# A change to a kernel

A Trainium2 kernel in raw Bass. Each change is traced through the code before it is run; then its result is given, and at the end why.

## The inputs

From the reference program:

~~~python
D_MODEL = 2048
BATCH = 1
SEQ = 512
DEPTH = 1
DEC_BATCH = 8
DEC_SEQ = 1
PAST_LEN = 1024
PAGE_SIZE = 128
MIX_WIDTH = D_MODEL
HEAD_DIM = 128
SB_HEADS = (MIX_WIDTH // 2) // HEAD_DIM
CM_DIM = 128
CM_HEADS = (MIX_WIDTH - SB_HEADS * HEAD_DIM) // CM_DIM
SB_W = SB_HEADS * HEAD_DIM
CM_W = CM_HEADS * CM_DIM
IN_W = 3 * SB_W + 2 * CM_W
CHUNK = 128
Q_BLOCK = 128
D_FF = ((8 * D_MODEL // 3 + 255) // 256) * 256
PLE_DIM = 256
EPS = 1e-6
SB_SCALE = 1.0 / math.sqrt(HEAD_DIM)
SB_BIAS_MIN = 2.0
SB_BIAS_MAX = 8.0
kernel_name = "hymba_stickbreak_chunkmlp_decode_step"
_drawn_inputs = setup_inputs
def setup_inputs(seed: int = 0) -> dict:
    key = jax.random.key(seed)
    ks = jax.random.split(key, 32)
    n_pages = PAST_LEN // PAGE_SIZE
    n_used = DEC_BATCH * n_pages
    n_phys = n_used + max(1, n_used // 4)
    def nrm(k, shape, s):
        return jax.random.normal(k, shape, jnp.float32) * s
    def gain(k, shape):
        return 1.0 + 0.1 * jax.random.normal(k, shape, jnp.float32)
    page_table = jax.random.permutation(ks[4], n_phys)[:n_used].reshape(DEC_BATCH, n_pages).astype(jnp.int32)
    sb_bias = (-jnp.linspace(SB_BIAS_MIN, SB_BIAS_MAX, SB_HEADS, dtype=jnp.float32)[None, :]
               + nrm(ks[25], (DEPTH, SB_HEADS), 0.1))
    return {
        "x_prompt": nrm(ks[0], (BATCH, SEQ, D_MODEL), 1.0),
        "x_sample": nrm(ks[1], (DEC_BATCH, DEC_SEQ, D_MODEL), 1.0),
        "cache_k": nrm(ks[2], (DEPTH, n_phys, PAGE_SIZE, SB_HEADS, HEAD_DIM), 1.0),
        "cache_v": nrm(ks[3], (DEPTH, n_phys, PAGE_SIZE, SB_HEADS, HEAD_DIM), 1.0),
        "page_table": page_table,
        "p_prompt": nrm(ks[5], (DEPTH, BATCH, SEQ, PLE_DIM), 1.0),
        "p_sample": nrm(ks[6], (DEPTH, DEC_BATCH, DEC_SEQ, PLE_DIM), 1.0),
        "g_mix": gain(ks[7], (DEPTH, D_MODEL)),
        "w_in": nrm(ks[8], (DEPTH, D_MODEL, IN_W), D_MODEL ** -0.5),
        "g_q": gain(ks[9], (DEPTH, HEAD_DIM)),
        "g_k": gain(ks[10], (DEPTH, HEAD_DIM)),
        "sb_bias": sb_bias,
        "sgu_ln_g": gain(ks[11], (DEPTH, CM_HEADS, CM_DIM)),
        "sgu_ln_b": nrm(ks[12], (DEPTH, CM_HEADS, CM_DIM), 0.02),
        "w_s": nrm(ks[13], (DEPTH, CM_HEADS, CHUNK, CHUNK), CHUNK ** -0.5),
        "b_s": gain(ks[14], (DEPTH, CM_HEADS, CHUNK)),
        "g_out_sb": gain(ks[15], (DEPTH, SB_W)),
        "g_out_cm": gain(ks[16], (DEPTH, CM_W)),
        "w_out": nrm(ks[17], (DEPTH, MIX_WIDTH, D_MODEL), MIX_WIDTH ** -0.5),
        "g_ffn": gain(ks[18], (DEPTH, D_MODEL)),
        "w_gate": nrm(ks[19], (DEPTH, D_MODEL, D_FF), D_MODEL ** -0.5),
        "w_up": nrm(ks[20], (DEPTH, D_MODEL, D_FF), D_MODEL ** -0.5),
        "w_down": nrm(ks[21], (DEPTH, D_FF, D_MODEL), D_FF ** -0.5),
        "g_ple": gain(ks[22], (DEPTH, D_MODEL)),
        "w_ple_gate": nrm(ks[23], (DEPTH, D_MODEL, D_MODEL), D_MODEL ** -0.5),
        "w_ple_proj": nrm(ks[24], (DEPTH, PLE_DIM, D_MODEL), PLE_DIM ** -0.5),
    }
def setup_inputs(seed=0):
    import zlib
    import numpy as np
    out = dict(_drawn_inputs(seed))
    spreads = {}
    factors = {'sgu_ln_b': 2.908, 'g_ple': 4.359}
    for name, (base, spread) in spreads.items():
        noise = np.random.default_rng([zlib.crc32(name.encode()), seed]).standard_normal(out[name].shape)
        drawn = base * np.exp(spread * noise) if base else spread * noise
        out[name] = __import__('jax').numpy.asarray(drawn.astype(out[name].dtype))
    for name, factor in factors.items():
        out[name] = (out[name] * factor).astype(out[name].dtype)
    return out
~~~

## The kernel

This version passes the check below. Parts that the changes do not touch are left out, as marked.

~~~python
from collections import defaultdict, deque, namedtuple
from contextlib import ExitStack
import concourse.bass as bass
from concourse import mybir
F32 = mybir.dt.float32
F32R = mybir.dt.float32r
I32 = mybir.dt.int32
ALU = mybir.AluOpType
ACT = mybir.ActivationFunctionType
AXIS = mybir.AxisListType
P = 128
D_MODEL = 2048
PROMPT = 512
SAMPLES = 8
TOK = PROMPT + SAMPLES
HALF = TOK // 2
HEADS = 8
PAGES = 8
N_PHYS = 80
D_FF = 5632
EPS = 1e-6
SCALE = float(P) ** -0.5
KT = D_MODEL // P
# ... lines 24 to 26 left out
U_MLP = HEADS
U_KV = U_MLP + 2 * HEADS
U_OUT = U_KV + 2 * HEADS
U_OUT_SB = U_OUT + 8
U_FFN = U_OUT_SB + 8
U_LOOP = U_FFN + 2 * FFN_GROUP
CHUNK_UNITS = 3 * FFN_GROUP
# ... lines 34 to 39 left out
GROUPS = KT // 2
# ... lines 41 to 48 left out
DOWN_COPIES = 5
PROJ_JOBS = 4
UNIT_JOBS = 7
DOWN_JOBS = 4 * UNIT_JOBS
CHUNK_COPIES = 4 * DOWN_COPIES
# ... lines 54 to 72 left out
    slot, kind, value = FREE.popleft()
# ... lines 74 to 81 left out
    for unit, half in ((a, 0), (b, 0), (b, 1), (a, 1)):
# ... lines 83 to 106 left out
    items, end, sums, pairs = [], KT, 0, 0
    for c in range(FFN_CHUNKS):
        unit = U_LOOP + CHUNK_UNITS * (c - 1) if c else U_FFN
# ... lines 110 to 126 left out
def tiles_before(u):
    if u <= U_OUT:
        return u
    if u <= U_FFN:
        return T_OUT + 2 * (u - U_OUT)
    return T_FFN + u - U_FFN
X_PIECES = [0, 2, 4, 6, 8, 12, 16]
X_SQUARES = KT
# ... lines 135 to 137 left out
RING = 2
# ... lines 139 to 143 left out
N_PAGES = SAMPLES * PAGES
K_MOST = 4
def k_period(j):
    return K_PERIOD + j // K_PER[0] if j < K_WIDE else U_KV + (j - K_WIDE) // K_PER[1]
# ... lines 148 to 242 stand in the diff
def k_pages(period):
    return [j for j in range(N_PAGES) if k_period(j) == period]
# ... lines 245 to 251 left out
def build(nc, w_units, x_t, p_t, cache_k, cache_v, page_table, g_mix, g_out, g_ffn, g_ple, g_q, g_k,
# ... lines 253 to 257 left out
    with ExitStack() as ctx:
        def sb(name, shape, dt=F32, where=ctx):
            return where.enter_context(nc.sbuf_tensor(name, shape, dt))
        def sem(name):
            return ctx.enter_context(nc.semaphore(name))
# ... lines 263 to 279 left out
        with ExitStack() as early:
# ... lines 281 to 286 left out
            with ExitStack() as before_keep:
                k_third = sb("k_third", [P, HEADS * P], where=before_keep)
# ... lines 289 to 295 stand in the diff
            chunk_v = sb("chunk_v", [P, HEADS, SAMPLES], where=early)
        with ExitStack() as ffn:
# ... lines 298 to 302 left out
        with ExitStack() as early:
            q = sb("q", [P, HEADS, TOK], where=early)
            o_cm = sb("o_cm", [P, HEADS, TOK], where=early)
# ... lines 306 to 315 left out
        ones_r = sb("ones_r", [P, P], F32R)
        ones = ones_r[:, :].bitcast(F32)
# ... lines 318 to 321 left out
        gain_ple = sb("gain_ple", [P, KT])
# ... lines 323 to 328 stand in the diff
            later_r = sb("later_r", [P, P], F32R, where=mixer)
            later = later_r[:, :].bitcast(F32)
            causal = sb("causal", [P, P], where=mixer)
            ident = sb("ident", [P, P], where=mixer)
# ... lines 333 to 340 left out
            a_s = sb("a_s", [P, 3, PAGES * HEADS], where=mixer)
# ... lines 342 to 356 left out
            part = sb("part", [P, 4, HALF], where=ffn)
# ... lines 358 to 369 left out
        out_ps = ctx.enter_context(nc.psum_tensor("out_ps", [P, 4, 512], F32))
        pair_ps = ctx.enter_context(nc.psum_tensor("pair_ps", [P, 2, 512], F32))
        tok_mix = ctx.enter_context(nc.psum_tensor("tok_mix", [P, 2, 512], F32))
        tok_ps, mix_ps = tok_mix[:, 0, :], tok_mix[:, 1, :]
        def tile_ps(t):
            return out_ps[:, 2 * (t % 2):2 * (t % 2) + 2, 0:HALF]
        def k_slot(j):
# ... lines 377 to 389 stand in the diff
            return w_raw[:, slot // 2, slot % 2 * 2 * SUB:(slot % 2 + 1) * 2 * SUB]
# ... lines 391 to 418 left out
        DOWN_BANKS = (bank_x, bank_z, bank_v, bank_x, bank_z, bank_y, bank_v)
# ... lines 420 to 429 left out
        gain_in = sem("gain_in")
# ... lines 431 to 437 stand in the diff
        p_in = sem("p_in")
# ... lines 439 to 447 left out
        chunk_out = sem("chunk_out")
# ... lines 449 to 454 stand in the diff
        root_done = sem("root_done")
# ... lines 456 to 459 left out
        a_s_done = sem("a_s_done")
# ... lines 461 to 473 left out
        x_lo_done = sem("x_lo_done")
        sum_done = sem("sum_done")
        out_read = sem("out_read")
# ... lines 477 to 505 left out
        first_hi_done = sem("first_hi_done")
# ... lines 507 to 517 stand in the diff
        sb_sum_done = sem("sb_sum_done")
        out_done = sem("out_done")
        ended = sem("ended")
        x_sum_ready = sem("x_sum_ready")
        ms_ready = sem("ms_ready")
# ... lines 523 to 543 left out
        def _(sp):
# ... lines 545 to 588 left out
            for u in range(U_FFN):
# ... lines 590 to 599 left out
                if U_KV + 2 <= u <= U_OUT and u % 2 == 0:
# ... lines 601 to 603 left out
                    sp.wait_ge(out_read, U_KV + 2 * i + 2)
# ... lines 605 to 607 left out
                    sp.dma_start(chunk_v_t, chunk_v[:, :, :]).then_inc(chunk_out, 16)
# ... lines 609 to 617 stand in the diff
                    sp.wait_ge(sb_sum_done, 1)
# ... lines 619 to 628 left out
            def load(i):
# ... lines 630 to 683 left out
        def _(pool):
            steps = [0]
            def chained(ins):
                steps[0] += 1
                ins.then_inc(pool_step, 1)
                pool.wait_ge(pool_step, steps[0])
# ... lines 690 to 697 stand in the diff
                                       base=0, pattern=[[1, P]], channel_multiplier=-1))
            chained(pool.affine_select(out=ident[:, :], in_=ones[:, :], compare_op=ALU.is_equal,
# ... lines 700 to 702 left out
            pool.affine_select(out=w_mix[:, :, :], in_=w_mix[:, :, :], compare_op=ALU.is_ge, fill=0.0,
                               base=0, pattern=[[0, HEADS], [1, P]], channel_multiplier=-1)\
# ... lines 705 to 735 stand in the diff
            pool.wait_ge(table_in, 16)
            pool.wait_ge(x_lo_done, KT)
# ... lines 738 to 754 stand in the diff
            while n > SAMPLES:
                n //= 2
                chained(pool.tensor_tensor(y[:, 0, 0:n], y[:, 0, 0:n], y[:, 0, n:2 * n], ALU.add))
            pool.tensor_tensor(sb_r[:, PROMPT:TOK], sb_r[:, PROMPT:TOK], y[:, 0, 0:n], ALU.add).then_inc(sb_sum_done, 1)
            def sum_squares(n, k, square):
                pool.wait_ge(sq_done, X_SQUARES + 3 * HEADS + n * KT + k + 1)
                if k:
                    ins = pool.tensor_tensor(h_sum[:, :], h_sum[:, :], square, ALU.add)
                else:
                    ins = pool.tensor_copy(h_sum[:, :], square)
                ins.then_inc(h_sum_done, 1)
# ... lines 766 to 803 left out
        def _(act):
# ... lines 805 to 807 left out
            def chained(ins):
                steps[0] += 1
                ins.then_inc(act_step, 1)
                act.wait_ge(act_step, steps[0])
# ... lines 812 to 828 left out
            def rstd(n):
                act.wait_ge(ms_ready, n + 1)
                act.activation(halves(sq[:, :]), pair, ACT.Ln, bias=eps[:, 0:1], scale=1.0 / P)\
                    .then_inc(ln_done, 1)
                act.wait_ge(ln_done, n + 1)
                act.activation(sq[:, :], sq[:, :], ACT.Exp, scale=-0.5).then_inc(rstd_done, 1)
            def square_head(n, src):
# ... lines 836 to 841 stand in the diff
                    act.wait_ge(av_ready, i)
                chained(act.activation(z[:, 0:1024], pair_flat, ACT.Identity, bias=bias[:, i:i + 1],
                                       scale=SCALE))
                act.activation(z[:, 1024:CELLS], mix_ps[:, 0:CELLS - 1024], ACT.Identity,
                               bias=bias[:, i:i + 1], scale=SCALE).then_inc(z_done, 1)
            def take_turned(u):
                act.wait_ge(turned, turns.index(u) + 1)
# ... lines 849 to 853 left out
            def take_attention(i):
                act.wait_ge(av_ready, i + 1)
                act.activation(q[:, i, 0:PROMPT], tok_ps[:, :], ACT.Copy).then_inc(tok_read, 1)
            def soften(jobs):
# ... lines 858 to 861 left out
                for l, _, done in jobs:
                    act.activation(l, l, ACT.Ln, bias=one[:, 0:1]).then_inc(done, 1)
            def weights_of_sample(u):
                if u - 1 in SUM_END:
# ... lines 866 to 885 stand in the diff
                act.wait_ge(z_s_done, SUM_END.index(u) + 1)
                return [(soft_s[:, :], z_s[:, :], soft_s_done)]
            def square_residual(k):
                act.wait_ge(h_final, k + 1)
                act.activation(f[:, k, :], h[:, k, :], ACT.Square).then_inc(sq_done, 1)
            def weigh_residual(k):
# ... lines 892 to 895 left out
                act.activation(f[:, k, :], h[:, k, :], ACT.Copy, scale=gain_ffn[:, k:k + 1]).then_inc(f_done, 1)
# ... lines 897 to 923 left out
            for u in range(1, U_FFN):
# ... lines 925 to 933 left out
                elif u <= U_KV and u % 2 == 1:
# ... lines 935 to 940 left out
                    split_w(u + 1)
# ... lines 942 to 954 stand in the diff
# ... lines 955 to 960 left out
                elif u < U_OUT and u % 2 == 1:
                    i = (u - U_KV - 1) // 2
                    split_w(u + 1)
# ... lines 964 to 978 stand in the diff
                    i = (u - U_KV - 2) // 2
                    if u == U_OUT:
                        act.wait_ge(out_done, U_OUT)
# ... lines 982 to 989 left out
# ... lines 990 to 996 stand in the diff
# ... lines 997 to 999 left out
                else:
# ... lines 1001 to 1008 stand in the diff
# ... lines 1009 to 1012 left out
                if u == U_OUT_SB + 2:
                    act.wait_ge(p_in, 16)
                    act.wait_ge(v_out, 16 * HEADS)
                    for k in range(2):
                        act.activation(p_hi[:, k, :], p_raw[:, k, :], ACT.Copy).then_inc(p_hi_done, 1)
# ... lines 1018 to 1020 left out
                if u == SB_ROOT:
# ... lines 1022 to 1028 stand in the diff
            def take_proj(n):
# ... lines 1030 to 1032 left out
                act.activation(halves(proj_stage[:, n % STAGES, :]), tile_ps(n), ACT.Copy).then_inc(proj_taken, 1)
            def high_op(i, g, src, built_at):
                act.wait_ge(op_built, built_at + g + 1)
                act.activation(ops[i][0][:, 4 * g:4 * g + 4, :], src, ACT.Copy).then_inc(op_hi_done, 1)
# ... lines 1037 to 1235 left out
        def _(dve):
            count = {}
            def chained(ins, done=vec_step):
                count[done.name] = count.get(done.name, 0) + 1
                ins.then_inc(done, 1)
                dve.wait_ge(done, count[done.name])
# ... lines 1242 to 1280 left out
            def keep_sample(b):
# ... lines 1282 to 1286 left out
                def page(x, pg):
                    return x[:, pg * HEADS:(pg + 1) * HEADS]
                chained(dve.tensor_copy(page(soft_s, PAGES - 2), page(keep_s, PAGES - 1)))
                for pg in range(PAGES - 3, -1, -1):
# ... lines 1291 to 1323 stand in the diff
                chained(dve.tensor_tensor(z_s[:, :], z_s[:, :], tok_ps[:, 0:PAGES * HEADS], ALU.subtract),
# ... lines 1325 to 1347 left out
            def out_tile(n, r):
                m = n % KT
                if n in (0, H_KEYS, H_PAGES):
                    dve.wait_ge(h_in[(0, H_KEYS, H_PAGES).index(n)], 16)
# ... lines 1352 to 1357 stand in the diff
                if k == 0:
                    dve.wait_ge(first_hi_done, 1)
                    dve.tensor_tensor(w_lo[:, 0, 0:FIRST_COLS], w_raw[:, 0, 0:FIRST_COLS], w_hi[:, 0, 0:FIRST_COLS],
                                      ALU.subtract).then_inc(first_lo_done, 1)
                if k == 1:
                    dve.wait_ge(hi_done, 1)
                    dve.tensor_tensor(w_lo[:, 0, FIRST_COLS:8 * P], w_raw[:, 0, FIRST_COLS:8 * P],
                                      w_hi[:, 0, FIRST_COLS:8 * P], ALU.subtract).then_inc(lo_done, 1)
# ... lines 1366 to 1377 left out
            for u in range(1, U_FFN):
                t = u - 1
                pages = waiting + k_pages(u)
                later_pages = [j for j in pages[1:] if j % PAGES == 0]
                n_now = min(pages.index(later_pages[0]) if later_pages else len(pages), K_MOST)
                pages, waiting = pages[:n_now], pages[n_now:]
# ... lines 1384 to 1387 left out
                if u <= U_OUT:
                    if t > U_KV and t % 2 == 1 and t > U_KV + 2:
                        dve.wait_ge(v_out, 16 * ((t - U_KV - 1) // 2))
                    take(t, y[:, t % 2, :], x_r[:, :])
# ... lines 1392 to 1397 stand in the diff
                    normalise(t, q[:, t, :], y[:, t % 2, :], gain_q[:, 0:1])
                elif u <= U_KV + 1 and u % 2 == 1:
# ... lines 1400 to 1402 left out
                    else:
                        i = (u - U_MLP - 3) // 2
                        dve.wait_ge(mixed, i + 1)
                        chained(dve.tensor_tensor(
                            o_cm[:, i, 0:PROMPT].rearrange("p (c n) -> p c n", c=4),
                            mix_ps[:, :].rearrange("p (c n) -> p c n", c=4),
# ... lines 1409 to 1415 stand in the diff
                    if u - 1 in SUM_END:
                        weigh_sample(SUM_END.index(u - 1))
                    if u < U_KV:
# ... lines 1419 to 1421 left out
                        chained(dve.scalar_tensor_tensor(out=halves(vg[:, :]), in0=pair, scalar=-1.0 / P,
                                                         in1=halves(vg[:, :]), op0=ALU.mult, op1=ALU.add),
# ... lines 1424 to 1430 stand in the diff
                    chained(dve.tensor_copy(chunk_v[:, i, :], vg[:, PROMPT:TOK]))
                    chained(dve.tensor_scalar(o_cm[:, i, PROMPT:TOK], vg[:, PROMPT:TOK], w00[:, i:i + 1],
# ... lines 1433 to 1435 left out
                elif u <= U_OUT and u % 2 == 0:
                    i = (u - U_KV - 2) // 2
                    if u == U_OUT:
                        for k in range(HEADS):
                            low_x(HEADS + k, o_cm[:, k, :], gain_out[:, HEADS + k:HEADS + k + 1])
                    low_w(u + 1, 0)
# ... lines 1442 to 1448 stand in the diff
                else:
# ... lines 1450 to 1457 left out
                if U_KV < u < U_OUT and u % 2 == 1:
                    i = (u - U_KV - 1) // 2
# ... lines 1460 to 1466 stand in the diff
                            weigh_sample(SUM_END.index(u - 1))
# ... lines 1468 to 1479 left out
                if u in SUM_END and u <= U_KV:
                    keep_sample(SUM_END.index(u))
                while pages:
# ... lines 1483 to 1490 stand in the diff
                        dve.tensor_tensor(p_lo[:, k, :], p_raw[:, k, :], p_hi[:, k, :], ALU.subtract)\
# ... lines 1492 to 1765 left out
        def _(pe):
# ... lines 1767 to 1792 left out
            pair_free = [None]
            mix_free = [None]
            def wait_free(free, reader):
                if free[0]:
                    pe.wait_ge(*free[0])
                free[0] = reader
            def sum_features(x, ready, done, reader):
                pe.wait_ge(ready, done)
                wait_free(pair_free, reader)
                for a in range(2):
                    mm = pe.matmul(pair_ps[:, a, 0:HALF], ones[:, :], x[:, a * HALF:(a + 1) * HALF],
                                   start=True, stop=True)
# ... lines 1805 to 1810 stand in the diff
                for c in range(4):
                    mm = pe.transpose(tok_ps[:, c * P:(c + 1) * P], src[:, c * P:(c + 1) * P], ident[:, :])
                mm.then_inc(turned, 1)
            def mix(i):
# ... lines 1815 to 1817 left out
                for c in range(4):
                    mm = pe.matmul(mix_ps[:, c * P:(c + 1) * P], v_tok[:, c, :], w_mix[:, i, :],
# ... lines 1820 to 1835 left out
            def sum_later(i):
                wait_free(pair_free, (pair_read, i + 2))
                wait_free(mix_free, (arg_done, i + 1))
                for part in (keep_hi, keep_lo):
# ... lines 1840 to 1858 left out
                    pe.matmul(mix_ps[:, 0:256], ones_r[:, :], part[:, 256:512], start=False, stop=False,
                              skip_group_check=True)
                    mm = pe.matmul(mix_ps[:, P:2 * P], ones_r[:, :], part[:, 896:1024], start=False, stop=last,
                                   skip_group_check=True)
                mm.then_inc(later_ready, 1)
            def attend(i, u):
# ... lines 1865 to 1869 left out
                for kb in range(3):
                    n = (3 - kb) * P
# ... lines 1872 to 1903 stand in the diff
                n = (PAGES - 1) * HEADS
                pe.matmul(tok_ps[:, 0:PAGES * HEADS], later[:, :], keep_s[:, :], start=True, stop=False,
                          skip_group_check=True)
                pe.matmul(tok_ps[:, 0:n], ones[:, :], soft_s[:, 0:n], start=False, stop=True,
# ... lines 1908 to 1913 stand in the diff
                between = {}
                if u == 1:
# ... lines 1916 to 1922 stand in the diff
                        .then_inc(mean_ready, 1)
# ... lines 1924 to 1936 left out
                elif u == U_OUT + 2:
                    between[10] = lambda: attend(HEADS - 1, U_OUT + 1)
# ... lines 1939 to 1948 stand in the diff
                    unit(u, 1, in_operand, between=between)
                else:
                    slot0 = HEADS if u < U_OUT_SB else 0
                    n0 = KT if u < U_OUT_SB else KT + HEADS
                    unit(u, 2, lambda b: in_operand(slot0 + b % 8), between=between,
# ... lines 1954 to 1960 stand in the diff
                    for hd in range(HEADS):
                        mm = pe.transpose(pair_flat[0:SAMPLES, hd * P:(hd + 1) * P], q[:, hd, PROMPT:TOK],
                                          ident[:, :])
                    mm.then_inc(q_rows_ready, 1)
# ... lines 1965 to 2212 left out
~~~

## The check

Each version is built for the chip and then run in the instruction-level simulator with its race detector on. The run must end, and the outputs must be finite and agree with the reference within bounds. A version can fail by a data race, a semaphore race, a deadlock, NaN or inf, wrong values, a read of memory that it has not written, or a refusal by the build. The simulator fills memory that was never written with NaN and refuses most reads of bytes that still belong to an earlier tile.

## Change 1, to the kernel above

~~~diff
--- before.py
+++ after.py
@@ -148,95 +148,20 @@
 LAST_K = [k_period(PAGES * b + PAGES - 1) for b in range(SAMPLES)]
 SUM_END = [p + 1 + (p + 1) % 2 for p in LAST_K]
 V_SLOTS = 3
-O_SLOTS = 4
-Page = namedtuple("Page", "by weigh add slot at early")
-def v_plan():
-    plan = []
-    def tensor(u, at, slot):
-        plan.append(Page("tensor", u, None, slot, at, False))
-    def scalar(u, added, slot, early=False):
-        plan.append(Page("scalar", u, added, slot, None, early))
-    def vector(u, slot):
-        plan.append(Page("vector", u, u, slot, None, False))
-    for b in range(1):
-        for pg in range(PAGES):
-            tensor(16 + 3 * b + pg // 3, (7, 11, 14)[pg % 3] if pg < 6 else (11, 14)[pg % 3], (1, 0, 2)[pg % 3])
-    scalar(19, None, 2)
-    scalar(19, 20, 1, early=True)
-    tensor(19, 14, 0)
-    scalar(20, 20, 0)
-    vector(20, 1)
-    tensor(21, 9, 0)
-    tensor(21, 11, 1)
-    tensor(22, 5, 0)
-    scalar(22, None, 1)
-    scalar(22, 23, 2, early=True)
-    tensor(22, 14, 0)
-    scalar(23, 23, 0)
-    vector(23, 2)
-    tensor(24, 7, 0)
-    tensor(24, 11, 2)
-    tensor(25, 8, 0)
-    for first, total, free in ((25, 2, 0), (29, 0, 2)):
-        scalar(first, None, total)
-        scalar(first, first, 1)
-        for u, at in ((first + 1, 11), (first + 3, 13)):
-            tensor(u, at, free)
-            scalar(u, u + 1, 1, early=True)
-            if u == first + 1:
-                scalar(first + 2, first + 2, free)
-                scalar(first + 2, first + 2, 1)
-    total, free = 2, 0
-    scalar(33, None, total)
-    scalar(33, 33, 1)
-    tensor(34, 11, free)
-    scalar(34, 35, 1, early=True)
-    scalar(35, 35, free)
-    scalar(35, 35, 1)
-    vector(36, free)
-    vector(36, 1)
-    total, free = free, total
-    scalar(37, None, total)
-    scalar(37, 37, 1)
-    vector(38, free)
-    vector(38, 1)
-    scalar(39, 39, free)
-    scalar(39, 39, 1)
-    vector(40, free)
-    tensor(41, 13, 1)
-    for slot, u, added in zip((3, 4, 5, 6, 4, 5, 6, 4), (41, 41, 41, 42, 43, 43, 44, 45), (None, 42, 42, 43, 44, 44, 45, 45)):
-        scalar(u, added, slot)
-    return plan
-V_PLAN = v_plan()
-V_SUM = {21: (1, 14), 24: (2, 14), 29: (3, 14), 33: (4, 14), 36: (5, 14), 41: (6, 11), 45: (7, 14)}
-V_UNITS = sorted({(page.weigh, j // PAGES) for j, page in enumerate(V_PLAN) if page.by == "tensor"} |
-                 {(u, b) for u, (b, _) in V_SUM.items()})
+V_AT, TURN_AT = 13, 9
+Page = namedtuple("Page", "unit slot")
+V_UNIT_PAGES = ((0, 16, (3, 3, 2)), (1, 19, (2, 2, 2, 2)), (2, 23, (3, 3, 2)), (3, 26, (3, 3, 2)),
+                (4, 29, (3, 3, 2)), (5, 32, (3, 3, 2)), (6, 35, (3, 3, 2)), (7, 38, (3, 3, 2)))
+V_PLAN = [Page(first + i, 0) for _, first, counts in V_UNIT_PAGES for i, n in enumerate(counts) for _ in range(n)]
+V_PLAN = [Page(page.unit, j % V_SLOTS) for j, page in enumerate(V_PLAN)]
+V_LAST = {first + len(counts) - 1: b for b, first, counts in V_UNIT_PAGES}
+V_TURN = {u + 1: b for u, b in V_LAST.items()}
+V_UNITS = sorted({page.unit for page in V_PLAN})
+ROW_AT = HALF + 2 * HEADS
 def v_pages(u):
-    return [j for j, page in enumerate(V_PLAN) if page.by == "tensor" and page.weigh == u]
-def v_first(b):
-    return [j for j in range(PAGES * b, PAGES * (b + 1)) if V_PLAN[j].by != "tensor"][0]
-def v_turn(j):
-    return [page.slot for page in V_PLAN[:j]].count(V_PLAN[j].slot)
-def v_before(j):
-    return max((i for i in range(j) if V_PLAN[i].slot == V_PLAN[j].slot), default=None)
-def pages_by(by, j):
-    return len([page for page in V_PLAN[:j + 1] if page.by == by])
-def is_first(j):
-    return V_PLAN[j].by != "tensor" and j == v_first(j // PAGES)
-def sums_before(b):
-    return len([x for x, _ in V_SUM.values() if x <= b])
-def adds_before(j):
-    return len([i for i in range(j + 1) if V_PLAN[i].by != "tensor" and not is_first(i)])
-def v_freed(i):
-    page = V_PLAN[i]
-    if page.by == "tensor":
-        return page.weigh + page.at / 16 + 0.03
-    if is_first(i):
-        return [u + at / 16 + 0.03 for u, (b, at) in V_SUM.items() if b == i // PAGES][0]
-    if page.early:
-        return page.add + 0.3
-    late = i + 1 == len(V_PLAN) or V_PLAN[i + 1].add != page.add
-    return page.add + (0.85 if page.add < U_OUT and (page.add % 2 or page.add < U_KV) else 0.5) + (0.08 if late else 0)
+    return [j for j, page in enumerate(V_PLAN) if page.unit == u]
+def v_reads(u):
+    return len([x for x in V_UNITS if x <= u])
 DIAG = lambda kb: slice(kb * P, (kb + 1) * P)
 OFF = {0: 512, 1: 1024, 2: 896}
 CELLS = 1280
@@ -289,7 +214,9 @@
             with ExitStack() as plain_keep:
                 keep = sb("keep", [P, CELLS], where=plain_keep)
             keep_lo = sb("keep_lo", [P, CELLS], F32R, where=early)
-            pool_sq = sb("pool_sq", [P, TOK], where=early)
+            pool_sq = sb("pool_sq", [P, HALF], where=early)
+            v_rows = sb("v_rows", [P, 2, P], where=early)
+            sb("pad_rows", [P, 4], where=early)
             z_s = sb("z_s", [P, PAGES * HEADS], where=early)
             soft_s = sb("soft_s", [P, PAGES * HEADS], where=early)
             keep_s = sb("keep_s", [P, PAGES * HEADS], where=early)
@@ -323,6 +250,9 @@
         table = sb("table", [1, N_PAGES], I32)
         with ExitStack() as mixer:
             sq = sb("sq", [P, TOK], where=mixer)
+            with ExitStack() as heads_only:
+                sq_lo = sb("sq_lo", [P, TOK], F32R, where=heads_only)
+                sq_hi = sb("sq_hi", [P, TOK], F32R, where=heads_only)
             sb_r = sb("sb_r", [P, TOK], where=mixer)
             cm_r = sb("cm_r", [P, TOK], where=mixer)
             x_r = sb("x_r", [P, TOK], where=mixer)
@@ -377,13 +307,12 @@
             return k_third[:, :] if K_SLOT[j] == 2 else k_ring[:, K_SLOT[j], :]
         def v_slot(j):
             i = V_PLAN[j].slot
-            if i >= V_SLOTS:
-                first = (i - V_SLOTS) * HEADS * P
-                return o_cm[:, :, :].rearrange("p h n -> p (h n)")[:, first:first + HEADS * P]
             return acc[:, :] if i == RING else v_ring[:, i, :]
-        def o_s_ps(u, b):
-            first = HALF + HEADS * (b % 2)
-            return out_ps[:, 2 * ((tiles_before(u + 1) - 1) % 2) + 1, first:first + HEADS]
+        def rows_ps(u):
+            first = 2 * ((tiles_before(u + 1) - 1) % 2)
+            return out_ps[:, first:first + 2, ROW_AT:ROW_AT + P]
+        def o_s_ps(u):
+            return out_ps[:, 2 * ((tiles_before(u + 1) - 1) % 2) + 1, HALF:HALF + HEADS]
         def raw_slot(slot):
             if slot == RAW_SLOTS - 1:
                 return w_fifth[:, :]
@@ -431,7 +360,7 @@
         consts_in = sem("consts_in")
         table_in = sem("table_in")
         k_in = [sem(f"k_in{i}") for i in range(3)]
-        v_in = [sem(f"v_in{i}") for i in range(V_SLOTS + O_SLOTS)]
+        v_in = [sem(f"v_in{i}") for i in range(V_SLOTS)]
         q_rows_out = sem("q_rows_out")
         q_rows_in = sem("q_rows_in")
         h_in = [sem(f"h_in{i}") for i in range(3)]
@@ -449,6 +378,8 @@
         hi_done = sem("hi_done")
         x_hi_done = sem("x_hi_done")
         sq_done = sem("sq_done")
+        sq_hi_done = sem("sq_hi_done")
+        sq_lo_done = sem("sq_lo_done")
         gelu_done = sem("gelu_done")
         ln_done = sem("ln_done")
         rstd_done = sem("rstd_done")
@@ -507,11 +438,9 @@
         first_lo_done = sem("first_lo_done")
         ones_built = sem("ones_built")
         pool_step = sem("pool_step")
+        rows_zeroed = sem("rows_zeroed")
+        rows_read = sem("rows_read")
         v_used = sem("v_used")
-        v_weighed = sem("v_weighed")
-        v_scaled = sem("v_scaled")
-        v_added = sem("v_added")
-        total_used = sem("total_used")
         v_read = sem("v_read")
         h_sum_done = sem("h_sum_done")
         cm_sum_done = sem("cm_sum_done")
@@ -609,9 +538,8 @@
                 if u == LAST_K[-1] + 3:
                     sp.wait_ge(z_s_done, SAMPLES)
                     sp.dma_start(h[:, 0:H_KEYS, :], x_t[:, 0:H_KEYS, :]).then_inc(h_in[0], 16)
-                if u == V_UNITS[-2][0]:
-                    sp.wait_ge(v_used, pages_by("tensor", N_PAGES - 1))
-                    sp.wait_ge(total_used, len(V_SUM) - 1)
+                if u == V_UNITS[-1] + 1:
+                    sp.wait_ge(v_used, N_PAGES)
                     sp.dma_start(h[:, H_KEYS:H_PAGES, :], x_t[:, H_KEYS:H_PAGES, :]).then_inc(h_in[1], 16)
                 if u == U_OUT + 4:
                     sp.wait_ge(av_ready, HEADS)
@@ -690,8 +618,6 @@
             pool.memset(ones[:, :], 1.0).then_inc(ones_built, 1)
             pool.wait_ge(ones_built, 1)
             chained(pool.memset(eps[:, :], EPS))
-            chained(pool.memset(cm_r[:, :], 0.0))
-            chained(pool.memset(sb_r[:, :], 0.0))
             chained(pool.affine_select(out=later_r[:, :], in_=ones[:, :], compare_op=ALU.is_gt, fill=0.0,
                                        base=0, pattern=[[-1, P]], channel_multiplier=1))
             chained(pool.affine_select(out=causal[:, :], in_=ones[:, :], compare_op=ALU.is_gt, fill=0.0,
@@ -705,31 +631,24 @@
                 .then_inc(built, 1)
             def load_v(j):
                 page = pool.value_load(table[0:1, j:j + 1], min_val=0, max_val=N_PHYS - 1)
-                before, slot_of_v = v_before(j), V_PLAN[j].slot
-                if before is None:
-                    if slot_of_v >= V_SLOTS:
-                        pool.wait_ge(x_lo_done, KT + HEADS)
-                    elif slot_of_v == RING:
-                        pool.wait_ge(q_rows_out, 16)
-                elif V_PLAN[before].by == "tensor":
-                    pool.wait_ge(v_used, pages_by("tensor", before))
-                elif is_first(before):
-                    pool.wait_ge(total_used, sums_before(before // PAGES))
-                else:
-                    pool.wait_ge(v_added, adds_before(before))
+                if j >= V_SLOTS:
+                    pool.wait_ge(v_used, j - V_SLOTS + 1)
+                elif V_PLAN[j].slot == RING:
+                    pool.wait_ge(q_rows_out, 16)
                 pool.dma_start(v_slot(j),
                                cache_v[bass.ds(page, 1), :, :].rearrange("a p n -> (a p) n"))\
                     .then_inc(v_in[V_PLAN[j].slot], 16)
             def add_squares(x, total, cols, done=pool_step):
-                chained(pool.tensor_tensor(pool_sq[:, cols], x, x, ALU.mult))
-                ins = pool.tensor_tensor(total[:, cols], total[:, cols], pool_sq[:, cols], ALU.add)
-                if done is pool_step:
-                    chained(ins)
-                else:
-                    ins.then_inc(done, 1)
-                    pool.wait_ge(done, 1)
-            jobs = [(U_OUT + 0.45 if v_before(j) is None else v_freed(v_before(j)), "load", j)
-                    for j in range(V_SLOTS, N_PAGES)]
+                for a in range(2):
+                    part = slice(a * cols // 2, (a + 1) * cols // 2)
+                    chained(pool.tensor_tensor(pool_sq[:, 0:cols // 2], x[:, part], x[:, part], ALU.mult))
+                    ins = pool.tensor_tensor(total[:, part], total[:, part], pool_sq[:, 0:cols // 2], ALU.add)
+                    if a == 0 or done is pool_step:
+                        chained(ins)
+                    else:
+                        ins.then_inc(done, 1)
+                        pool.wait_ge(done, 1)
+            jobs = [(V_PLAN[j - V_SLOTS].unit + V_AT / 16 + 0.1, "load", j) for j in range(V_SLOTS, N_PAGES)]
             jobs += [(U_MLP + 3.5 + 2 * i, "mlp", i) for i in range(HEADS)]
             jobs += [(U_KV + 3.97 + 2 * i, "attention", i) for i in range(HEADS - 1)]
             jobs += [(U_OUT + 3.9, "attention", HEADS - 1)]
@@ -738,17 +657,20 @@
             pool.wait_ge(sq_done, X_SQUARES)
             for j in range(V_SLOTS):
                 load_v(j)
+            pool.wait_ge(ms_ready, HEADS)
+            chained(pool.memset(cm_r[:, :], 0.0))
+            chained(pool.memset(sb_r[:, :], 0.0))
             for _, kind, i in sorted(jobs):
                 if kind == "load":
                     load_v(i)
                 elif kind == "mlp":
                     pool.wait_ge(cm_done, i + 1)
-                    add_squares(o_cm[:, i, :], cm_r, slice(0, TOK), cm_sum_done if i == HEADS - 1 else pool_step)
+                    add_squares(o_cm[:, i, :], cm_r, TOK, cm_sum_done if i == HEADS - 1 else pool_step)
                 else:
                     pool.wait_ge(tok_read, reads_before("av", U_KV + 3 + 2 * i) + 1)
-                    add_squares(q[:, i, 0:PROMPT], sb_r, slice(0, PROMPT),
+                    add_squares(q[:, i, 0:PROMPT], sb_r, PROMPT,
                                 sb_sum_done if i == HEADS - 1 else pool_step)
-            pool.wait_ge(v_read, len(V_UNITS))
+            pool.wait_ge(v_read, SAMPLES)
             samples = q[:, :, PROMPT:TOK]
             n = HEADS * SAMPLES
             chained(pool.tensor_tensor(y[:, 0, 0:n].rearrange("p (h s) -> p h s", s=SAMPLES), samples, samples, ALU.mult))
@@ -836,6 +758,11 @@
                 if n:
                     act.wait_ge(norm_done, n)
                 act.activation(sq[:, :], src, ACT.Square).then_inc(sq_done, 1)
+                if n < HEADS:
+                    if n:
+                        act.wait_ge(ms_ready, n)
+                    act.wait_ge(sq_done, X_SQUARES + n + 1)
+                    act.activation(sq_hi[:, :], sq[:, :], ACT.Copy).then_inc(sq_hi_done, 1)
             def logits(i):
                 act.wait_ge(z_ready, i + 1)
                 if i:
@@ -866,20 +793,8 @@
                     b = SUM_END.index(u - 1)
                     act.wait_ge(arg_s_done, b + 1)
                     if b >= 3:
-                        act.wait_ge(v_used, pages_by("tensor", PAGES * (b - 2) - 1))
-                        act.wait_ge(v_weighed, pages_by("vector", PAGES * (b - 2) - 1))
+                        act.wait_ge(v_used, PAGES * (b - 2))
                     act.activation(a_s[:, b % 3, :], z_s[:, :], ACT.Exp).then_inc(a_s_done, 1)
-            def weigh_pages(u, n=None):
-                pages = [j for j, page in enumerate(V_PLAN) if page.by == "scalar" and page.weigh == u]
-                for j in pages if n is None else pages[n:n + 1]:
-                    b, pg = divmod(j, PAGES)
-                    act.wait_ge(a_s_done, b + 1)
-                    act.wait_ge(v_in[V_PLAN[j].slot], 16 * (v_turn(j) + 1))
-                    for hd in range(HEADS):
-                        values = v_slot(j)[:, hd * P:(hd + 1) * P]
-                        at = pg * HEADS + hd
-                        ins = act.activation(values, values, ACT.Copy, scale=a_s[:, b % 3, at:at + 1])
-                    ins.then_inc(v_scaled, 1)
             def sample_job(u):
                 if u not in SUM_END:
                     return []
@@ -942,13 +857,11 @@
                     weights_of_sample(u)
                     act.wait_ge(centred, i + 1)
                     square_head(HEADS + i, vg[:, :])
-                    weigh_pages(u)
                 elif u <= U_KV:
                     i = (u - U_MLP - 2) // 2
                     rstd(HEADS + i)
                     soften(sample_job(u))
                     split_w(u + 1)
-                    weigh_pages(u)
                     if i:
                         act.wait_ge(mixed, i)
                     take_turned(u)
@@ -964,15 +877,12 @@
                     act.wait_ge(out_read, t + 1)
                     square_head(2 * HEADS + i, y[:, t % 2, :])
                     if i:
-                        weigh_pages(u, 0)
                         act.wait_ge(arg_done, i)
                         act.activation(z[:, :], z[:, :], ACT.Exp).then_inc(a_done, 1)
                         weights_of_sample(u)
                     rstd(2 * HEADS + i)
                     if not i:
                         weights_of_sample(u)
-                        weigh_pages(u, 0)
-                    weigh_pages(u, 1)
                     if i:
                         take_attention(i - 1)
                 elif u <= U_OUT:
@@ -990,7 +900,6 @@
                     else:
                         act.wait_ge(mixed, HEADS)
                     take_turned(u)
-                    weigh_pages(u)
                     if u < U_OUT:
                         high_keep(i)
                 elif u == U_OUT + 2:
@@ -1001,8 +910,6 @@
                     split_w(u + 1)
                 if u == U_OUT + 3:
                     take_attention(HEADS - 1)
-                if u > U_OUT:
-                    weigh_pages(u)
                 if u == U_OUT + 1:
                     high_keep(HEADS - 1)
                 if u > U_OUT_SB:
@@ -1022,7 +929,7 @@
                     root(2, HEADS * P, sb_r[:, :])
                     load_ln_exp()
                 if u == min(SB_SPLITS):
-                    act.wait_ge(v_read, len(V_UNITS))
+                    act.wait_ge(v_read, SAMPLES)
                 if u in SB_SPLITS:
                     for k in SB_SPLITS[u]:
                         split(x_hi[:, k, :], q[:, k, :], gain_out[:, k:k + 1])
@@ -1291,33 +1198,16 @@
                     chained(dve.tensor_tensor(page(soft_s, pg), page(soft_s, pg + 1), page(keep_s, pg + 1),
                                               ALU.add), keep_s_done if pg == 0 else vec_step)
             def take_values(u):
-                for n, (v_u, b) in enumerate(V_UNITS):
-                    if v_u == u:
-                        dve.wait_ge(out_done, tiles_before(u + 1))
-                        sums = q[:, :, PROMPT + b]
-                        if b not in [x for _, x in V_UNITS[:n]]:
-                            dve.tensor_copy(sums, o_s_ps(u, b)).then_inc(v_read, 1)
-                        else:
-                            dve.wait_ge(v_read, n)
-                            dve.tensor_tensor(sums, sums, o_s_ps(u, b), ALU.add).then_inc(v_read, 1)
-            def weigh_page(j):
-                b, pg = divmod(j, PAGES)
-                dve.wait_ge(v_in[V_PLAN[j].slot], 16 * (v_turn(j) + 1))
-                values = v_slot(j).rearrange("p (h d) -> p h d", h=HEADS)
-                weights = a_s[:, b % 3, pg * HEADS:(pg + 1) * HEADS].unsqueeze(2).to_broadcast([P, HEADS, P])
-                dve.wait_ge(a_s_done, b + 1)
-                chained(dve.tensor_tensor(values, values, weights, ALU.mult), v_weighed)
-            def add_page(j):
-                if V_PLAN[j].by == "scalar":
-                    dve.wait_ge(v_scaled, pages_by("scalar", j))
-                total = v_slot(v_first(j // PAGES))
-                chained(dve.tensor_tensor(total, total, v_slot(j), ALU.add), v_added)
-            def pages_of(u, early=False):
-                for j, page in enumerate(V_PLAN):
-                    if page.by == "vector" and page.weigh == u and not early:
-                        weigh_page(j)
-                    if page.add == u and page.early == early and not is_first(j):
-                        add_page(j)
+                if u in V_TURN:
+                    dve.wait_ge(out_done, tiles_before(u + 1))
+                    dve.tensor_copy(q[:, :, PROMPT + V_TURN[u]], o_s_ps(u)).then_inc(v_read, 1)
+                if u in V_UNITS:
+                    dve.wait_ge(out_done, tiles_before(u + 1))
+                    if V_PLAN.index((u, V_PLAN[v_pages(u)[0]].slot)) % PAGES == 0:
+                        dve.tensor_copy(v_rows[:, :, :], rows_ps(u)).then_inc(rows_read, 1)
+                    else:
+                        dve.wait_ge(rows_read, v_reads(u) - 1)
+                        dve.tensor_tensor(v_rows[:, :, :], v_rows[:, :, :], rows_ps(u), ALU.add).then_inc(rows_read, 1)
             def weigh_sample(b):
                 dve.wait_ge(later_s_ready, b + 1)
                 count[tok_read.name] = reads_before("later", SUM_END[b])
@@ -1352,6 +1242,7 @@
                 take(T_OUT + n, sq[:, :], r[:, :])
                 chained(dve.tensor_tensor(h[:, m, :], h[:, m, :], sq[:, :], ALU.add),
                         h_final if n >= KT else vec_step)
+            dve.memset(out_ps[:, :, ROW_AT:ROW_AT + P], 0.0).then_inc(rows_zeroed, 1)
             dve.wait_ge(gain_in, 16)
             for k in range(KT):
                 low_x(k, h[:, k, :], gain_mix[:, k:k + 1])
@@ -1392,6 +1283,8 @@
                 else:
                     out_tile(2 * (u - U_OUT) - 1, cm_r if u <= U_OUT_SB else sb_r)
                 if u <= U_MLP:
+                    dve.wait_ge(sq_hi_done, t + 1)
+                    dve.tensor_tensor(sq_lo[:, :], sq[:, :], sq_hi[:, :], ALU.subtract).then_inc(sq_lo_done, 1)
                     if u > 1:
                         low_w(u + 1, 0)
                         low_w(u + 1, 1)
@@ -1409,7 +1302,6 @@
                             b_mix[:, i, :].unsqueeze(1).to_broadcast([P, 4, P]), ALU.add), mix_read)
                         dve.wait_ge(gelu_done, 2 * i + 2)
                         chained(dve.tensor_tensor(o_cm[:, i, :], o_cm[:, i, :], ug[:, :], ALU.mult), cm_done)
-                    pages_of(u, early=True)
                     score_next(early=True)
                     low_w(u + 1, 0)
                     low_w(u + 1, 1)
@@ -1424,7 +1316,6 @@
                                 centred)
                 elif u <= U_KV:
                     i = (u - U_MLP - 2) // 2
-                    pages_of(u, early=True)
                     score_next(early=True)
                     normalise(HEADS + i, vg[:, :], vg[:, :], lng[:, i:i + 1], vec_step)
                     chained(dve.tensor_scalar(vg[:, :], vg[:, :], lnb[:, i:i + 1], None, ALU.add), norm_done)
@@ -1442,7 +1333,6 @@
                     low_w(u + 1, 1)
                     score_next()
                     if u < U_OUT:
-                        pages_of(u)
                         keep_head(i)
                     if u in SUM_END:
                         keep_sample(SUM_END.index(u))
@@ -1460,7 +1350,6 @@
                     if u > U_KV + 1:
                         low_w(u + 1, 0)
                         low_w(u + 1, 1)
-                    pages_of(u, early=True)
                     if i:
                         exponents(i - 1)
                         if u - 1 in SUM_END:
@@ -1483,8 +1372,6 @@
                     score_next()
                 if U_KV < u < U_OUT and u % 2 == 0:
                     low_keep((u - U_KV - 2) // 2)
-                if u % 2 or u <= U_KV or u >= U_OUT:
-                    pages_of(u)
                 if u == U_OUT_SB + 2:
                     for k in range(2):
                         dve.wait_ge(p_hi_done, k + 1)
@@ -1805,6 +1692,14 @@
                 return mm
             def sum_head(n):
                 sum_features(sq, sq_done, X_SQUARES + n + 1, (ln_done, n + 1)).then_inc(ms_ready, 1)
+            def sum_query_head(n):
+                pe.wait_ge(sq_lo_done, n + 1)
+                wait_free(pair_free, (ln_done, n + 1))
+                for x in (sq_hi, sq_lo):
+                    for a in range(2):
+                        mm = pe.matmul(pair_ps[:, a, 0:HALF], ones_r[:, :], x[:, a * HALF:(a + 1) * HALF],
+                                       start=x is sq_hi, stop=x is sq_lo)
+                mm.then_inc(ms_ready, 1)
             def turn(src, u, ready, done):
                 pe.wait_ge(ready, done)
                 pe.wait_ge(tok_read, reads_before("turn", u))
@@ -1872,32 +1767,26 @@
                     mm = pe.matmul(tok_ps[:, PROMPT - n:PROMPT], v_tok[:, kb, :], z[:, OFF[kb]:OFF[kb] + n],
                                    start=False, stop=kb == 2, skip_group_check=True)
                 mm.then_inc(av_ready, 1)
-            def wait_sums(u):
-                earlier = [x for x, _ in V_UNITS if x <= u - 2]
-                if earlier:
-                    pe.wait_ge(v_read, len(earlier))
-            def weigh_values(j, u):
-                b, pg = divmod(j, PAGES)
-                pages = [i for i in v_pages(u) if i // PAGES == b]
-                if j == pages[0]:
-                    pe.wait_ge(a_s_done, b + 1)
-                pe.wait_ge(v_in[V_PLAN[j].slot], 16 * (v_turn(j) + 1))
-                if j == pages[0]:
-                    wait_sums(u)
-                for hd in range(HEADS):
-                    at = pg * HEADS + hd
-                    mm = pe.matmul(o_s_ps(u, b)[:, hd:hd + 1], v_slot(j)[:, hd * P:(hd + 1) * P],
-                                   a_s[:, b % 3, at:at + 1], start=False, stop=j == pages[-1],
-                                   skip_group_check=True)
-                mm.then_inc(v_used, 1)
-            def sum_total(u, b):
-                first = v_first(b)
-                pe.wait_ge(v_added, adds_before(PAGES * (b + 1) - 1))
-                wait_sums(u)
-                for hd in range(HEADS):
-                    mm = pe.matmul(o_s_ps(u, b)[:, hd:hd + 1], v_slot(first)[:, hd * P:(hd + 1) * P], ones[:, 0:1],
-                                   start=False, stop=True, skip_group_check=True)
-                mm.then_inc(total_used, 1)
+            def weigh_values(u):
+                pages = v_pages(u)
+                b = pages[0] // PAGES
+                pe.wait_ge(a_s_done, b + 1)
+                pe.wait_ge(rows_read, v_reads(u - 2))
+                for j in pages:
+                    pg = j % PAGES
+                    pe.wait_ge(v_in[V_PLAN[j].slot], 16 * (j // V_SLOTS + 1))
+                    for hd in range(HEADS):
+                        row, at = 32 * (hd % 4), pg * HEADS + hd
+                        mm = pe.matmul(rows_ps(u)[row:row + 1, hd // 4, :], a_s[:, b % 3, at:at + 1],
+                                       v_slot(j)[:, hd * P:(hd + 1) * P], start=False, stop=j == pages[-1],
+                                       skip_group_check=True)
+                    mm.then_inc(v_used, 1)
+            def turn_rows(u):
+                pe.wait_ge(rows_read, v_reads(u - 1))
+                pe.wait_ge(v_read, V_TURN[u])
+                for a in range(2):
+                    pe.matmul(o_s_ps(u)[:, 4 * a:4 * a + 4], v_rows[:, a, :], ident[:, 0:P:32],
+                              start=False, stop=True, skip_group_check=True)
             def sum_later_sample(b, u):
                 pe.wait_ge(keep_s_done, b + 1)
                 pe.wait_ge(tok_read, reads_before("later", u))
@@ -1908,6 +1797,7 @@
                           skip_group_check=True).then_inc(later_s_ready, 1)
             def in_operand(b):
                 return x_hi[:, b, :], x_lo[:, b, :]
+            pe.wait_ge(rows_zeroed, 1)
             unit(0, 1, in_operand, each=lambda b: pe.wait_ge(x_lo_done, b + 1))
             pe.wait_ge(built, 1)
             for u in range(1, U_FFN):
@@ -1916,7 +1806,7 @@
                     between[14] = lambda: sum_features(x_r, sum_done, 1, (root_done, 1))\
                         .then_inc(x_sum_ready, 1)
                 elif u <= U_MLP:
-                    between[8] = lambda n=u - 1 if u > 2 else 0: sum_head(n)
+                    between[8] = lambda n=u - 1 if u > 2 else 0: sum_query_head(n)
                 elif u < U_KV and u % 2 == 1:
                     i = (u - U_MLP - 1) // 2
                     between[6] = lambda i=i: sum_features(vg, gelu_done, 2 * i + 1, (centred, i + 1))\
@@ -1939,10 +1829,10 @@
                 elif u == SB_ROOT:
                     between[2] = lambda: sum_features(sb_r, sb_sum_done, 2, (root_done, 3))\
                         .then_inc(x_sum_ready, 1)
-                for j in v_pages(u):
-                    between[V_PLAN[j].at] = lambda j=j, u=u: weigh_values(j, u)
-                if u in V_SUM:
-                    between[V_SUM[u][1]] = lambda u=u: sum_total(u, V_SUM[u][0])
+                if u in V_UNITS:
+                    between[V_AT] = lambda u=u: weigh_values(u)
+                if u in V_TURN:
+                    between[TURN_AT] = lambda u=u: turn_rows(u)
                 if u - 1 in SUM_END:
                     between[4] = lambda u=u: sum_later_sample(SUM_END.index(u - 1), u - 1)
                 if u < U_OUT:
@@ -1954,7 +1844,7 @@
                          each=(lambda b: pe.wait_ge(x_lo_done, n0 + b % 8 + 1))
                          if u in (U_OUT, U_OUT_SB) else None)
                 if u == 2:
-                    sum_head(1)
+                    sum_query_head(1)
                 elif u == U_MLP:
                     pe.wait_ge(norm_done, HEADS)
                     wait_free(pair_free, (pair_read, 1))
~~~

### Trace

1. Inventory, in diff order.
 - Planning: the scalar/vector/tensor V plan becomes one PE plan. `V_PLAN[j].slot` is j % 3, `V_UNITS` is redefined, and `V_TURN` and `ROW_AT` = 276 are new.
 - SBUF: `pool_sq` is halved; `v_rows` and `pad_rows` are added; `sq_lo` and `sq_hi` sit in a closed stack ahead of `sb_r`, `cm_r`.
 - PSUM: `rows_ps(u)` covers two banks at columns 276..403; `o_s_ps(u)` covers 260..267 of one bank.
 - Semaphores: `sq_hi_done`, `sq_lo_done`, `rows_zeroed` and `rows_read` are added, `v_weighed`, `v_scaled`, `v_added` and `total_used` removed; `v_in` has 3.
 - SP: the h load waits for `v_used` 64 at u=41.
 - Pool: new load waits, halved squares, memsets of `cm_r`, `sb_r` moved later.
 - ACT: `sq_hi` copy added, page weighing removed.
 - DVE: row sums, `sq_lo`, a PSUM memset; page work removed.
 - PE: `sum_query_head`, `weigh_values`, `turn_rows`.

2. Plan by hand. The counts per sample sum to 8. Unit 16 has j0,1,2; unit 17 has j3,4,5; unit 18 has j6,7; unit 19 has j8,9; the last, unit 40, has j62,63. `V_UNITS` is 16..40, 25 units. `V_TURN` is {19:0, 23:1, 26:2, 29:3, 32:4, 35:5, 38:6, 41:7}. No unit mixes samples, so `b = pages[0] // PAGES` is right for every page of the unit.

3. Space. `pool_sq` drops from 2080 to 1040 bytes; `v_rows` takes 1024 and `pad_rows` 16, again 2080. `sq_lo` and `sq_hi` are 2080 each and are released before `sb_r` and `cm_r` take the same bytes; `x_r` comes after. No growth.

4. Do those aliases collide? Pool clears `cm_r` and `sb_r` after `pool.wait_ge(ms_ready, HEADS)`. Unit 2 does n=0 and then n=1, unit 3 n=2, unit 8 n=7, so count 8 is the last read of `sq_hi`, `sq_lo` by PE, and that read followed both writers through `sq_lo_done`. The memsets cover all 520 columns before the first mlp job. Closed.

5. Query square cycle. For n=0 ACT writes `sq`, waits its own `sq_done`, writes `sq_hi`; DVE waits `sq_hi_done` 1 and writes `sq_lo`; PE waits `sq_lo_done` 1. `rstd(0)` overwrites `sq` only after `ms_ready` 1, after DVE's read. For n=4 ACT waits `norm_done` 4 and `ms_ready` 4, so PE has left `sq_hi` of n=3; DVE's rewrite of `sq_lo` follows that through `sq_hi_done` 5. n=7 is alike. At u=1 DVE produces `sq_lo` before `normalise`, so PE at unit 2, position 8, can proceed. Each bank's group begins with hi and ends with lo, both F32R, with `ones_r`. No cycle and no missing write.

6. Row matmuls. Stationary `a_s[:, b % 3, at:at + 1]` is [128,1], moving V is [128,128], output is partition 32*(hd%4) of bank first+hd//4. K agrees, N is 128, and columns end at 404 < 512. Output starts 0/32/64/96 are column tile positions that the Trainium skill's TensorE page allows. Does head 1 disturb head 0's bits? The PSUM page puts a bit per quadrant and column; the eight heads use eight different bank × quadrant pairs. The unit's opening matmuls clear the bits, so page one overwrites and the later pages accumulate.

7. What is in the other 124 partitions when DVE reads `rows_ps(u)`? `dve.memset(out_ps[:, :, ROW_AT:ROW_AT + P], 0.0)` writes all four banks, and PE waits `rows_zeroed` before unit 0. Projections use columns 0..259 and `o_s_ps` 260..267. A bit-clearing start leaves data alone. They stay zero, so no NaN enters the turn.

8. The turn. `v_rows[:, a, :]` against `ident[:, 0:P:32]` gives out[d,n] = v_rows[32n,a,d], which is head 4a+n, matching hd%4 and hd//4. Its columns had their bits cleared by this unit's tile. At u=41, with two tiles, position 9 lies in the second, whose start is b=8, and `o_s_ps` names that last tile. Values are right.

9. `rows_read` counts. Unit 16: copy, count 1. Unit 17 waits 1 and adds, 2. Unit 18 makes 3. Turn 19 waits v_reads(18)=3. DVE then reads unit 19 after `out_done`, hence after PE read `v_rows`, so the copy for sample 1 is ordered. `weigh_values(19)` waits v_reads(17)=2. Turn 41 waits 25. `V_PLAN.index((u, slot))` finds the unit's first page because slots in a unit differ; % 8 is zero for j=0, 8, 56 only where a sample begins.

10. Could turn 19 wait for a DVE that waits for PE beyond position 9 of unit 19? `take_values(18)` needs `out_done` of unit 18. Its call site is left out; it also decides whether the bank is read before `out_read` releases it. PE at position 9 is already past the start of a unit whose `w_lo` came from DVE iteration 18. The printed waits of that iteration ask nothing of unit 19. No cycle is visible.

11. V ring. Load j waits `v_used` j-2, exactly page j-3; j=3 waits 1, j=30 waits 28, j=63 waits 61. PE waits 16*(j//3+1) on slot j%3: j=63 gives 352 on slot 0, its 22nd load. Pool keys are unit+0.9125: loads for unit 17 (16.91) come before mlp 17.5, loads at 27.91 before attention at 27.97. No job sits ahead of a load that its own event needs.

12. `a_s` reuse. Sample b≥3 waits `v_used` 8(b-2): b=3 waits 8, reached in unit 18; b=7 waits 40, reached in unit 31. `SUM_END` depends on constants left out, so the exact margin for samples 5 to 7, now weighed from 32, 35 and 38, is not computable. PE waits `a_s_done` b+1, so only a cycle could hurt, and none is printed.

13. `between` keys. 13 and 9 are now fixed. Printed keys 14, 8, 6, 10, 4 and 2 do not collide; others are left out, and an overwritten key would lose a job.

14. Tails. SP at u=41 waits `v_used` 64, reached in unit 40, before refilling the pages' bytes. Pool waits `v_read` 8, which the eight `V_TURN` copies supply. `add_squares` with 520 or 512 covers both halves, and `cm_sum_done` and `sb_sum_done` still increment once each there.

15. Weighing. No fault was found. The riskiest new access is DVE's full 128-partition read of `rows_ps(u)`, closed by the `out_ps` memset with `pe.wait_ge(rows_zeroed, 1)`. What remains is unseen: `between` keys, the `take_values` call site and the K schedule. The forecast is a pass.

Verdict before the run: it passes the check (chance of passing: 80 in 100).

### Result

The version passed the check.

## Why change 1 passed

A near version failed with a data race:

~~~text
PsumBankConflict: PSUM bank conflict (core 0): PE WRITE(out_ps) and the earlier DVE READ(out_ps) both use PSUM bank 3, partitions 0-31, and nothing orders them: the earlier instruction is DVE instruction #548 and engine PE is only synchronized with DVE instructions through #547.
Prior Instruction I-9352 : DVE TensorTensor wait:S[out_done]>=42 out=[dt.float32@sq_set:[[520, 128], [1, 520]]] in=[dt.float32@out_ps_set+1024:[[2048, 128], [512, 2], [1, 260]], dt.float32@cm_r_set:[[520, 128], [1, 520]]] op=AluOpType.mult  update:S[out_read]++1
[cut]
~~~

From that version to this one:

~~~diff
--- before.py
+++ after.py
@@ -149,5 +149,5 @@
 SUM_END = [p + 1 + (p + 1) % 2 for p in LAST_K]
 V_SLOTS = 3
-V_AT, TURN_AT = 13, 7
+V_AT, TURN_AT = 13, 9
 Page = namedtuple("Page", "unit slot")
 V_UNIT_PAGES = ((0, 16, (3, 3, 2)), (1, 19, (2, 2, 2, 2)), (2, 23, (3, 3, 2)), (3, 26, (3, 3, 2)),
~~~

The fragile place is unit 41, the only unit that both turns rows and has two tiles. `o_s_ps(u)` takes its bank from `tiles_before(u + 1) - 1`, the unit's last tile. `U_OUT` is 40. With `T_OUT` equal to 40 (its line is left out, but it fits the message), unit 41 has tiles 42 and 43, so `o_s_ps(41)` is in bank 3.

The near version had `TURN_AT` 7. That is inside tile 42, which uses banks 0 and 1. Tile 41, in banks 2 and 3, could still be under read by DVE. The message shows this read: it waits `out_done` >= 42, reads two banks from offset 1024 and then raises `out_read`. `turn_rows` waits only on `rows_read` and `v_read`. The message says PE is synchronized through DVE #547, one instruction short of the read. That #547 is the last `v_rows` addition is likely, not printed.

With `V_AT, TURN_AT = 13, 9` the turn comes after tile 43 has opened. Opening it overwrites banks 2 and 3, so PE must already have waited for tile 41's `out_read`. The body of `unit` is left out; the pass supports that wait.

The rule comes from the message and the Trainium skill's PSUM page: two engines on one bank and quadrant must be ordered, even at disjoint columns. Columns 260..267 beside 0..259 give no protection.

On a chip. No chip run of this version is shown, and a pass in the simulator leaves that open.

The trace in hindsight. The forecast was right. Step 8 decided it: at unit 41 "position 9 lies in the second, whose start is b=8, and `o_s_ps` names that last tile". It used this for values and bits, and did not say that an earlier position would race with the read of tile 41. Step 15 named DVE's full 128-partition read of `rows_ps(u)` as the riskiest new access instead. Steps 10, 12 and 13 rested on left-out lines: the `take_values` call site, the K schedule and other `between` keys. For the simulator the pass settles all three: no cycle, no lost job that changes the result, and no race at the row reads.

To carry over. When a job is placed by position inside a unit that may hold one or two tiles, check for each two-tile unit that the position falls after the opening of the tile whose PSUM bank the job writes. Different columns of that bank do not make it safe against another engine's read.
